# A change to a kernel

A Trainium2 kernel in Tile. Each change is traced through the code before it is run; then its result is given, and at the end why.

## The inputs

From the reference program:

~~~python
D_MODEL = 1024
BATCH = 1
SEQ = 1024
DEPTH = 2
DEC_BATCH = 8
DEC_SEQ = 4
PAST_LEN = 4096
PAGE_SIZE = 128
ATT_HEADS = 8
ATT_KV_HEADS = 2
HEAD_DIM = 64
GROUP = ATT_HEADS // ATT_KV_HEADS
ATT_WIDTH = ATT_HEADS * HEAD_DIM
KV_WIDTH = ATT_KV_HEADS * HEAD_DIM
WINDOW = 128
Q_BLOCK = 128
ROT_DIM = HEAD_DIM // 4
ROPE_THETA = 500000.0
HG_HEADS = 4
HG_DK = 128
HG_DV = 128
HG_KEY_WIDTH = HG_HEADS * HG_DK
HG_VAL_WIDTH = HG_HEADS * HG_DV
HG_CHUNK = 32
MIX_WIDTH = ATT_WIDTH + HG_VAL_WIDTH
IN_WIDTH = ATT_WIDTH + 2 * KV_WIDTH + 2 * HG_KEY_WIDTH + 2 * HG_VAL_WIDTH
D_FF = 4 * D_MODEL
EPS = 1e-6
kernel_name = 'hymba_swa_sink_hgrn2_decoder_step'
_drawn_inputs = setup_inputs
def setup_inputs(seed: int = 0) -> dict:
    key = jax.random.key(seed)
    ks = jax.random.split(key, 16)
    f32 = jnp.float32
    nrm = lambda k, shape: jax.random.normal(k, shape, dtype=f32)
    return {
        'x_prompt': nrm(ks[0], (BATCH, SEQ, D_MODEL)),
        'x_sample': nrm(ks[1], (DEC_BATCH, DEC_SEQ, D_MODEL)),
        'cache_k': nrm(ks[2], (DEPTH, DEC_BATCH, WINDOW, ATT_KV_HEADS, HEAD_DIM)),
        'cache_v': nrm(ks[3], (DEPTH, DEC_BATCH, WINDOW, ATT_KV_HEADS, HEAD_DIM)),
        'state_hgrn': 0.3 * nrm(ks[4], (DEPTH, DEC_BATCH, HG_HEADS, HG_DK, HG_DV)),
        'attn_norm': 1.0 + 0.02 * nrm(ks[5], (DEPTH, D_MODEL)),
        'w_in': nrm(ks[6], (DEPTH, D_MODEL, IN_WIDTH)) * D_MODEL ** -0.5,
        'att_sinks': 0.5 * nrm(ks[7], (DEPTH, ATT_HEADS)),
        'hgrn_lower_bounds': 0.1 * nrm(ks[8], (DEPTH, HG_KEY_WIDTH)),
        'hgrn_out_norm': 1.0 + 0.02 * nrm(ks[9], (DEPTH, HG_DV)),
        'w_o': nrm(ks[10], (DEPTH, MIX_WIDTH, D_MODEL)) * MIX_WIDTH ** -0.5,
        'mlp_norm': 1.0 + 0.02 * nrm(ks[11], (DEPTH, D_MODEL)),
        'w_up': nrm(ks[12], (DEPTH, D_MODEL, D_FF)) * D_MODEL ** -0.5,
        'w_down': nrm(ks[13], (DEPTH, D_FF, D_MODEL)) * D_FF ** -0.5,
        'final_norm': 1.0 + 0.02 * nrm(ks[14], (D_MODEL,)),
    }
def setup_inputs(seed=0):
    import zlib
    import numpy as np
    out = dict(_drawn_inputs(seed))
    spreads = {}
    factors = {'att_sinks': 148.734, 'hgrn_out_norm': 5.361, 'final_norm': 23.164, 'mlp_norm': 4.012}
    for name, (base, spread) in spreads.items():
        noise = np.random.default_rng([zlib.crc32(name.encode()), seed]).standard_normal(out[name].shape)
        drawn = base * np.exp(spread * noise) if base else spread * noise
        out[name] = __import__('jax').numpy.asarray(drawn.astype(out[name].dtype))
    for name, factor in factors.items():
        out[name] = (out[name] * factor).astype(out[name].dtype)
    return out
~~~

## The kernel

This version passes the check below. Parts that the changes do not touch are left out, as marked.

~~~python
import bisect
from contextlib import ExitStack
import concourse.bass as bass
import concourse.tile as tile
from concourse import mybir
from concourse._compat import with_exitstack
F32 = mybir.dt.float32
F32R = mybir.dt.float32r
U8 = mybir.dt.uint8
AF = mybir.ActivationFunctionType
ALU = mybir.AluOpType
AX = mybir.AxisListType
PSUM = bass.MemoryType.PSUM
P = 128
D = 1024
KD = D // P
NP = 1024
NS = 32
T = NP + NS
DEPTH = 2
NB = 8
DFF = 4096
IN_W = 2816
EPS = 1e-6
NEG = -1e30
HALF = [(0, 512), (512, 544)]
CHUNK = [[(0, 512)], [(0, 272), (272, 272)]]
LATENCY = 0.2
MARGIN = 0.0
NPRE = 5
RP = 8
LEVELS = [1, 2, 4, 8, 16, 32, 64]
FG = 4
NG = DFF // (P * FG)
ORDER = [("k", 0), ("v", 0), ("q", 0), ("f", 0), ("h", 0), ("i", 0), ("g", 0), ("q", 1), ("f", 1), ("h", 1),
# ... lines 36 to 43 left out
):
    nc = tc.nc
    TE = nc.tensor
    clock = [0.0]
    ready, used, rings, held = {}, {}, {}, set()
    def key(x):
        return x.tensor.name
    def when(*tiles):
        return max([ready.get(key(t), 0.0) for t in tiles if t is not None] + [0.0])
    def fresh(t, ring, bufs):
        r = rings.setdefault(ring, [])
        if len(r) == bufs:
            old = min((k for k in r if k not in held), key=lambda k: used.get(k, 0.0))
            r.remove(old)
            used[key(t[:, 0:1])] = used.get(old, 0.0)
        r.append(key(t[:, 0:1]))
        return t
    def slot(ring, bufs, i=0):
        r = rings.get(ring, [])
        free = sorted(used.get(k, 0.0) for k in r if k not in held)
        free = [0.0] * (bufs - len(r)) + free
        return free[i] if i < len(free) else 1e9
    def hold(t):
        held.add(key(t[:, 0:1]))
    def drop(t):
        held.discard(key(t[:, 0:1]))
    def touch(t, ins, outs):
        for x in ins:
            used[key(x)] = max(used.get(key(x), 0.0), t)
        for x in outs:
            ready[key(x)] = max(ready.get(key(x), 0.0), t)
            used[key(x)] = max(used.get(key(x), 0.0), t)
    class Engine:
        def __init__(self, eng, cost):
            self.eng, self.cost, self.busy = eng, cost, []
        def place(self, t, d):
            i = bisect.bisect_left(self.busy, (t, t))
            if i and self.busy[i - 1][1] > t:
                t = self.busy[i - 1][1]
            while i < len(self.busy) and self.busy[i][0] < t + d:
                t = max(t, self.busy[i][1])
                i += 1
            self.busy.insert(i, (t, t + d))
            return t + d
        def __getattr__(self, op):
            f = getattr(self.eng, op)
            def call(*args, **kw):
                outs = [x for x in (kw["out"] if "out" in kw else args[0], kw.get("accum_out")) if x is not None]
                ins = [x for k, x in kw.items() if k not in ("out", "accum_out") and hasattr(x, "tensor")]
                t = max([when(*ins)] + [used.get(key(x), 0.0) for x in outs])
                d = self.cost(op, outs[0], kw)
                t = self.place(t, d)
                touch(t + LATENCY, ins, outs)
                return f(*args, **kw)
            return call
    def cols(x):
        n = 1
        for d in x.shape[1:]:
            n *= d
        return n
    table = [None]
    def act_cost(op, out, kw):
        t = 0.1 + 0.83e-3 * cols(out) + (0.18 if "accum_out" in kw else 0.0)
        if kw["func"] in (AF.Exp, AF.Sigmoid, AF.Sqrt) and kw["func"] != table[0]:
            table[0] = kw["func"]
            t += 1.28
        return t
    V = Engine(nc.vector, lambda op, out, kw: 0.06 + cols(out if op != "tensor_reduce" else kw["in_"]) * (
        6.3e-3 if op == "reciprocal" else 0.7e-3 if op in ("tensor_scalar", "tensor_copy") else 1.05e-3))
    S = Engine(nc.scalar, act_cost)
    G = Engine(nc.gpsimd, lambda op, out, kw: 0.05 + cols(out) * (2.3e-3 if op == "tensor_tensor" else 1.37e-3))
    DQ = Engine(nc.sync, None)
    def dma(out, in_):
        t = max(when(in_), used.get(key(out), 0.0))
        d = 0.05 + cols(out) * out.shape[0] * 4 / 3.6e5
        t = DQ.place(t + 1.1, d)
        touch(t + 0.9, [in_], [out])
        nc.sync.dma_start(out=out, in_=in_)
    const = ctx.enter_context(tc.tile_pool(name="const", bufs=1))
    wpool = ctx.enter_context(tc.tile_pool(name="wpool", bufs=2))
    act = ctx.enter_context(tc.tile_pool(name="act", bufs=16))
    psA = ctx.enter_context(tc.tile_pool(name="psA", bufs=2, space=PSUM))
    psM = ctx.enter_context(tc.tile_pool(name="psM", bufs=6, space=PSUM))
    dram = ctx.enter_context(tc.tile_pool(name="dram", bufs=1, space=bass.MemoryType.DRAM))
    ctx.enter_context(tc.manual_schedule(engines={mybir.EngineType.PE}))
    def mx(name="mx"):
        return fresh(psM.tile([P, 512], F32, tag="mx", name=name), "mx", 6)
    def load_const(src, shape, name, dt=F32):
        t = const.tile(list(shape), dt, name=name)
        dma(out=t, in_=src)
        return t
    ones = const.tile([P, P], F32, name="ones")
    V.memset(ones, 1.0)
    eps_t = const.tile([P, 1], F32, name="eps_t")
    V.memset(eps_t, EPS)
    qbd = const.tile([P, 2, 4, 2, 4, 4], F32, name="qbd")
    G.memset(qbd, 0.0)
    carry = const.tile([P, 4, P], F32, name="carry")
    rstd = [const.tile([P, n], F32, name=f"rstd{h}") for h, (_, n) in enumerate(HALF)]
    lmask = const.tile([P, 7 * 128], U8, name="lmask")
    slmask = const.tile([NS, 2, 16], U8, name="slmask")
    xd = [xt] + [dram.tile([KD, P, T], F32, name=f"xd{l}") for l in range(1, DEPTH)]
    mixd = [dram.tile([KD, P, T], F32, name=f"mixd{l}") for l in range(DEPTH)]
    def mm(out, lhsT, rhs, **kw):
        t = cols(rhs) * 4.167e-4 + 0.003 if rhs.dtype == F32R else max(0.21, cols(rhs) * 1.667e-3)
        t *= 0.6 if out.shape[0] == 64 else 1.0
        clock[0] = max(clock[0], when(lhsT, rhs), used.get(key(out), 0.0) if kw["start"] else 0.0) + t
        touch(clock[0] + LATENCY, [lhsT, rhs], [])
        ready[key(out)] = clock[0] + LATENCY
        TE.matmul(out, lhsT, rhs, **kw)
    def tp(out, in_, idn):
        clock[0] = max(clock[0], when(in_), used.get(key(out), 0.0)) + 0.11
        touch(clock[0] + LATENCY, [in_], [])
        ready[key(out)] = clock[0] + LATENCY
        TE.transpose(out, in_, idn)
    class Lane:
        def __init__(self, gens=(), banks=1):
            self.q, self.done, self.need, self.at, self.banks = list(gens), 0, [], 0.0, banks
        @property
        def ready(self):
            return max(self.at, when(*self.need))
        def add(self, gen):
            self.q.append(gen)
        def step(self):
            try:
                need = next(self.q[0])
                self.need, self.at = [], clock[0]
                if isinstance(need, (list, tuple)):
                    self.need = need
                else:
                    self.at += need or 0.0
            except StopIteration:
                self.q.pop(0)
                self.need, self.at = [], clock[0]
                self.done += 1
    att, hg = Lane(banks=2), Lane(banks=2)
    tasks = []
    def spawn(gen):
        tasks.append(Lane([gen]))
        return tasks[-1]
    def run(dense):
        more, at = True, 0.0
        while True:
            t0 = clock[0]
            if more and at <= t0:
                try:
                    at = next(dense) or 0.0
                except StopIteration:
                    more, at = False, 1e9
            for lane in tasks + [att, hg]:
                if lane.q and max(lane.ready + MARGIN, slot("mx", 6, lane.banks - 1)) <= clock[0]:
                    lane.step()
            tasks[:] = [t for t in tasks if t.q]
            waiting = [max(lane.ready + MARGIN, slot("mx", 6, lane.banks - 1)) for lane in tasks + [att, hg] if lane.q]
            if more and at > clock[0]:
                waiting.append(at)
            if not more and not waiting:
                return
            if clock[0] == t0 and waiting:
                clock[0] = max(t0 + 0.05, min(waiting))
    def view(t, offset, *dims):
        a = t[:, 0:1]
        return bass.AP(a.tensor, a.offset + offset, [list(a.ap[0])] + [list(d) for d in dims])
    def split(src, name, tag, pool, shape, scale=None):
        hi = pool.tile(shape, F32R, tag=tag, name=name + "h")
        lo = pool.tile(shape, F32R, tag=tag, name=name + "l")
        sc = 1.0 if scale is None else scale
        S.activation(out=hi, in_=src, func=AF.Identity, scale=sc)
        V.scalar_tensor_tensor(
            out=lo, in0=src, scalar=sc, in1=hi.bitcast(F32), op0=ALU.mult, op1=ALU.subtract)
        return hi, lo
    def load_w(src, kt, cols, lo_eng=None):
        raw = fresh(wpool.tile([P, kt, cols], F32, tag="wraw", name="wraw"), "wraw", 2)
        dma(out=raw, in_=src.rearrange("(k p) c -> p k c", p=P))
        sub = 1024 // kt
        blocks = []
        for s in range(cols // sub):
            piece = raw[:, :, s * sub:(s + 1) * sub]
            hi = fresh(wpool.tile([P, kt, sub], F32R, tag="whi", name="whi", bufs=3), "whi", 3)
            lo = fresh(wpool.tile([P, kt, sub], F32R, tag="wlo", name="wlo", bufs=3), "wlo", 3)
            S.activation(out=hi, in_=piece, func=AF.Copy)
            for k in range(0, kt, kt // 2):
                ks = slice(k, k + kt // 2)
                (lo_eng or G).tensor_tensor(out=lo[:, ks], in0=piece[:, ks], in1=hi[:, ks].bitcast(F32),
                                            op=ALU.subtract)
            for b in range(sub // P):
                blocks.append([(hi[:, k, b * P:(b + 1) * P], lo[:, k, b * P:(b + 1) * P]) for k in range(kt)])
        return blocks
    class Weights:
        def __init__(self):
            self.units, self.where, self.blocks, self.n = [], {}, {}, 0
        def add(self, key, src, kt):
            self.where[key] = len(self.units)
            self.units.append((src, kt))
        def load(self, lo_eng=None):
            src, kt = self.units[self.n]
            self.blocks[self.n] = load_w(src, kt, src.shape[1], lo_eng)
            self.n += 1
        def get(self, key, b):
            u = self.where[key]
            while self.n <= min(u + 1, len(self.units) - 1):
                self.load()
            return self.blocks[u][b]
    wide = [False]
    def dense(w, x, chunk, evac, need=None):
        o, n = chunk
        while True:
            a, m = slot("acc", 2), slot("mx", 6, 0 if wide[0] else 3)
            if min(a, m) <= clock[0]:
                break
            yield min(a, m)
        acc = mx("acc") if a > clock[0] or (wide[0] and m < a) else fresh(
            psA.tile([P, 512], F32, tag="acc", name="acc"), "acc", 2)
        last = len(w) - 1
        per = 1 if n > 300 else 2
        for k, (wh, wl) in enumerate(w):
            xh, xl = x[k]
            for i, (a, b) in enumerate(((wh, xh), (wh, xl), (wl, xh))):
                mm(acc[:, :n], a, b[:, o:o + n], start=(k == 0 and i == 0), stop=(k == last and i == 2))
            if k % per == per - 1 and k < last:
                yield
        while need is not None and not rstd_ok[need]:
            yield
        evac(acc[:, :n], o, n)
        yield
    rstd_ok = [False, False]
    def reciprocal(x):
        n = x.shape[-1]
        for o in range(0, n, n // RP):
            V.reciprocal(out=x[:, o:o + n // RP], in_=x[:, o:o + n // RP])
    class Norm:
        def __init__(self, pool, h, chunks=None, tag="ss"):
            self.pool, self.h, self.chunks, self.tag = pool, h, chunks or CHUNK[h], tag
            self.o, self.n = self.chunks[0][0], sum(n for _, n in self.chunks)
            self.ss = []
            rstd_ok[h] = False
        def add(self, k, x):
            n, ss = self.n, self.ss
            x = x[:, self.o:self.o + n]
            if k < 2:
                ss.append(self.pool.tile([P, 544], F32, tag=self.tag, name="ss", bufs=2)[:, :n])
                S.activation(out=ss[k], in_=x, func=AF.Square)
            else:
                sq = self.pool.tile([P, 544], F32, tag="tmp", name="sq", bufs=3)
                S.activation(out=sq[:, :n], in_=x, func=AF.Square)
                (V if k % 2 else G).tensor_tensor(out=ss[k % 2], in0=ss[k % 2], in1=sq[:, :n], op=ALU.add)
        def finish(self):
            ss, h = self.ss, self.h
            V.tensor_tensor(out=ss[1], in0=ss[0], in1=ss[1], op=ALU.add)
            yield [ss[1]]
            for o, n in self.chunks:
                ps = mx("ssp")
                mm(ps[:, :n], ones, ss[1][:, o - self.o:o - self.o + n], start=True, stop=True)
                S.activation(out=rstd[h][:, o:o + n], in_=ps[:, :n], func=AF.Sqrt, scale=1.0 / D, bias=eps_t)
                reciprocal(rstd[h][:, o:o + n])
            rstd_ok[h] = True
    def make_xg(xt, g, h, k):
        return split(xt[k][h], f"xg{h}", f"A{h}", act, [P, HALF[h][1]], scale=g[:, k:k + 1])
    ipL = tc.tile_pool(name="initL", bufs=1, reuse_waits="tile")
    ipR = tc.tile_pool(name="initR", bufs=1, reuse_waits="tile", side="right")
    pool, poolR = ipL.__enter__(), ipR.__enter__()
    W = Weights()
    up_of, down_reps, unit_of = {}, [2, 3], {}
    for l in range(DEPTH):
        for name, src, cnt in (("in", win, 22), ("o", wo, 8)):
# ... lines 309 to 327 left out
    def x_tiles(pool):
        return [[pool.tile([P, n], F32, name=f"xT{k}_{h}", tag=f"xT{k}_{h}") for h, (_, n) in enumerate(HALF)]
                for k in range(KD)]
    xT0 = x_tiles(poolR)
    def load_x(k, h):
        base, n = HALF[h]
        dma(out=xT0[k][h], in_=xt[k, :, base:base + n])
    load_x(0, 0)
    an_t = load_const(an, [P, DEPTH, KD], "an_t")
    W.load(V)
    load_x(1, 0)
    W.load(V)
    for k in range(2, KD):
        load_x(k, 0)
    W.load()
    for k in range(KD):
        load_x(k, 1)
    mn_t = load_const(mn, [P, DEPTH, KD], "mn_t")
    fn_t = load_const(fn, [P, KD], "fn_t")
# ... lines 347 to 354 left out
    dma(out=lmask, in_=lmask_d)
    dma(out=slmask, in_=slmask_d)
    nsink = const.tile([P, DEPTH, 4, 2], F32, name="nsink")
    V.tensor_scalar(out=nsink, in0=sink_t, scalar1=-1.0, scalar2=None, op0=ALU.mult)
    nsrow = const.tile([P, DEPTH], F32, name="nsrow")
    V.tensor_scalar(out=nsrow, in0=srow_t, scalar1=-1.0, scalar2=None, op0=ALU.mult)
    lb = const.tile([P, DEPTH, 4], F32, name="lb")
    om = const.tile([P, DEPTH, 4], F32, name="om")
    pe = const.tile([P, DEPTH, 4], F32, name="pe")
    pmx = const.tile([P, 4], F32, name="pmx")
    V.tensor_tensor(out=pmx, in0=lb_in[:, 0, :], in1=lb_in[:, 1, :], op=ALU.max)
    for l in range(DEPTH):
        V.tensor_tensor(out=pe[:, l, :], in0=lb_in[:, l, :], in1=pmx, op=ALU.subtract)
    S.activation(out=pe, in_=pe, func=AF.Exp)
    V.tensor_tensor(out=pmx, in0=pe[:, 0, :], in1=pe[:, 1, :], op=ALU.add)
    V.reciprocal(out=pmx, in_=pmx)
    for l in range(DEPTH):
        V.tensor_tensor(out=pe[:, l, :], in0=pe[:, l, :], in1=pmx, op=ALU.mult)
    V.tensor_tensor(out=pmx, in0=pe[:, 0, :], in1=pe[:, 1, :], op=ALU.add)
    for l in range(DEPTH):
        cum = pe[:, 0, :] if l == 0 else pmx
        V.tensor_tensor(out=lb[:, l, :], in0=cum, in1=pe[:, 0, :], op=ALU.subtract)
    V.tensor_scalar(out=lb, in0=lb, scalar1=0.0, scalar2=None, op0=ALU.max)
    V.tensor_scalar(out=om, in0=lb, scalar1=-1.0, scalar2=1.0, op0=ALU.mult, op1=ALU.add)
    def start():
        wide[0] = True
        xg = [[], []]
        pre = [fresh(psA.tile([P, 512], F32, tag="acc", name="acc"), "acc", 2) for _ in range(2)]
        pre += [mx("acc") for _ in range(NPRE - 2)]
        def part(b, k):
            w = W.get(*unit_of[0, "in", 0, b])
            for i, (a, x) in enumerate(((0, 0), (0, 1), (1, 0))):
                mm(pre[b], w[k][a], xg[0][k][x], start=(k == 0 and i == 0), stop=(k == KD - 1 and i == 2))
        def operands(h):
            norm = Norm(pool, h, tag=f"ss{h}")
            for k in range(KD):
                xg[h].append(make_xg(xT0, an_t[:, 0], h, k))
                norm.add(k, xT0[k][h])
            norm = norm.finish()
            next(norm)
            return norm
        norm = operands(0)
        for k in range(KD):
            for b in range(2):
                part(b, k)
        for k in range(KD):
            part(2, k)
        next(norm, None)
        norm = operands(1)
        for b in range(3, NPRE):
            for k in range(KD):
                part(b, k)
        next(norm, None)
        return xg, pre
    def mixer(l, xg, pre):
        hgm = tc.tile_pool(name=f"hg{l}", bufs=1, reuse_waits="tile")
        atm = tc.tile_pool(name=f"att{l}", bufs=1, reuse_waits="tile", side="right")
        poolH, poolA = hgm.__enter__(), atm.__enter__()
        att0, hg0 = att.done, hg.done
        def tile_of(pool):
            def t(tag, bufs=1, shape=None, name=None, dt=F32):
                return fresh(pool.tile(shape or [P, 544], dt, tag=tag, name=name or tag, bufs=bufs), tag, bufs)
            return t
# ... lines 418 to 420 left out
        spilled, free = [[], []], [False, False]
        def split_mix(k, h, t):
            n = HALF[h][1]
            mixhl[h][k] = split(t[:, :n], f"mx{h}", f"A{h}", act, [P, n])
        def load_mix(k, h):
            base, n = HALF[h]
            t = tH("mixH", 2, name="mixL")
            dma(out=t[:, :n], in_=mixd[l][k, :, base:base + n])
            split_mix(k, h, t)
        def spill_mix(k, h, t, n):
            base = HALF[h][0]
            dma(out=mixd[l][k, :, base:base + n], in_=t[:, :n])
        def stored(k, h):
            if free[h]:
                load_mix(k, h)
            else:
                spilled[h].append(k)
        def put_mix(k, h, t):
            if free[h]:
                split_mix(k, h, t)
            else:
                spill_mix(k, h, t, HALF[h][1])
                spilled[h].append(k)
        def set_free(h):
            free[h] = True
            for k in spilled[h]:
                load_mix(k, h)
        def attention(h, m, q):
# ... lines 449 to 498 left out
            def transposes(cc, i):
                pr = prs[cc]
                k0 = 1 if h == 0 and cc == 0 and i == 0 else 0
                tps = mx("tps").rearrange("p (a j t) -> p a j t", a=2, j=2)
                for j in range(2):
                    for a in range(k0, 2):
                        tp(tps[:, a, j, :], pr[j][:, i, a * P:(a + 1) * P], ident)
                pt = tA("pt", 2, [P, 2, 2, P])
                S.activation(out=pt[:, k0:], in_=tps[:, k0:], func=AF.Copy)
                return pt
            def values(cc, i, pt):
                c = 2 * cc + i
                first = h == 0 and c == 0
                for a in range(1 if first else 0, 2):
                    for j in range(2):
                        r = slice(j * 64, (j + 1) * 64)
                        v = vt[:, c, r] if a else vprev[:, 3, r] if c == 0 else vt[:, c - 1, r]
                        mm(ops[r, c * P:(c + 1) * P], v, pt[:, a, j, :], start=(first or a == 0), stop=(a == 1))
            scores(0)
            yield [q]
            scores(1)
            yield prs[0]
            ops = mx("aops")
            hold(ops)
            order = [(0, 0), (0, 1), (1, 0), (1, 1)]
            pt = transposes(*order[0])
            yield [pt]
# ... lines 526 to 529 left out
                yield [pt] + (prs[order[i + 2][0]] if i < 2 else [])
            mf = tA("mixA", 1)
            S.activation(out=mf[:, :512], in_=ops, func=AF.Copy)
            drop(ops)
            if h == 0:
                put_mix(m, h, mf)
            else:
# ... lines 537 to 589 left out
        def hgrn(h, hd, s):
# ... lines 591 to 684 left out
            if h == 1:
                dma(out=nsp[l, hd], in_=ss[:, 3, :])
            yield [ss, at, q]
            ops = mx("hops")
            hold(ops)
            for c in range(4):
                o = ops[:, c * P:(c + 1) * P]
                first = h == 0 and c == 0
                mm(o, hv[:, c, :], at[:, c * P:(c + 1) * P], start=True, stop=first)
                if not first:
                    sp = carry[:, hd, :] if c == 0 else ss[:, c - 1, :]
                    mm(o, sp, q[:, c * P:(c + 1) * P], start=False, stop=True)
            sq = tH("osq")
            S.activation(out=sq[:, 0:512], in_=ops, func=AF.Square)
            parts = [(ops, 0, 512)]
            if h == 1:
                hvs = s["hvs"]
                osp = mx("osp")
                hold(osp)
                mm(osp[:, 0:NS], hvs, ats, start=True, stop=False)
                for g, sg in enumerate(sgs):
                    ve = tH("kt", 1, [P, 4, P], name="ve", dt=F32R)
                    V.tensor_tensor(out=ve, in0=s["vst"].bitcast(F32).unsqueeze(1).to_broadcast([P, 4, P]),
                                    in1=bmask[:, g * 4:(g + 1) * 4].unsqueeze(2).to_broadcast([P, 4, P]),
# ... lines 709 to 718 left out
                                    op=ALU.mult)
                    V.tensor_tensor(out=sg, in0=sg, in1=kvs.rearrange("p (b e) -> p b e", b=4), op=ALU.add)
                    dma(out=nss[l, g * 4:(g + 1) * 4, hd].rearrange("b d e -> d b e"), in_=sg)
                S.activation(out=sq[:, 512:544], in_=osp[:, :NS], func=AF.Square)
                parts.append((osp, 512, NS))
            yield [sq]
            nps = [mx("onp") for _ in parts]
            for np_, (ps, o, w) in zip(nps, parts):
                mm(np_[:, :w], ones, sq[:, o:o + w], start=True, stop=True)
            for np_, (ps, o, w) in zip(nps, parts):
                S.activation(out=sq[:, o:o + w], in_=np_[:, :w], func=AF.Sqrt, scale=1.0 / P, bias=eps_t)
# ... lines 730 to 732 left out
            mf = tH("mixH", 2)
            for ps, o, w in parts:
                V.tensor_tensor(out=mf[:, o:o + w], in0=ps[:, :w], in1=sq[:, o:o + w], op=ALU.mult)
                drop(ps)
            G.tensor_tensor(out=mf[:, :n], in0=mf[:, :n], in1=s["gt"][:, :n], op=ALU.mult)
            put_mix(4 + hd, h, mf)
        for h in range(2):
# ... lines 740 to 814 left out
                def ev(ps, o, w):
                    V.tensor_tensor(out=z[:, o:o + w], in0=ps, in1=rstd[h][:, o:o + w], op=ALU.mult)
# ... lines 817 to 854 left out
                    def chain(h=h, m=m, s=s):
                        yield [s["q"], s["k"]]
                        yield from hgrn(h, m, s)
# ... lines 858 to 867 left out
        def finish_att():
            while att.done - att0 < 8:
                yield
            atm.__exit__(None, None, None)
        def finish_hg():
            while hg.done - hg0 < 8:
                yield
            hgm.__exit__(None, None, None)
        def half1_done():
            while None in mixhl[0]:
                yield
        return finish_att, finish_hg, half1_done, mixhl
    def main():
        xg, pre = start()
        ipR.__exit__(None, None, None)
        ipL.__exit__(None, None, None)
        for l in range(DEPTH):
            finish_att, finish_hg, half1_done, mixhl = yield from mixer(l, xg, pre)
            yield from half1_done()
            yield from finish_att()
            xp_ = tc.tile_pool(name=f"x{l}", bufs=1, reuse_waits="tile", side="right")
            poolX = xp_.__enter__()
            xT = x_tiles(poolX)
            ldt = lambda: poolX.tile([P, 544], F32, tag="tmp", name="xl", bufs=1)
            wide[0] = False
            xg2 = []
            def o_proj(h):
                base, n = HALF[h]
                norm = Norm(poolU, h) if h else None
                for m in range(KD):
                    w = W.get(*unit_of[l, "o", h, m])
                    xl = ldt()
                    dma(out=xl[:, :n], in_=xd[l][m, :, base:base + n])
                    def ev(ps, o, w_):
                        V.tensor_tensor(out=xT[m][h][:, o:o + w_], in0=ps, in1=xl[:, o:o + w_], op=ALU.add)
                    for chunk in CHUNK[h]:
                        yield from dense(w, mixhl[h], chunk, ev)
                    if h:
                        norm.add(m, xT[m][h])
                if h:
                    spawn(norm.finish())
                    xg2.append([make_xg(xT, mn_t[:, l], h, k) for k in range(KD)])
            yield from o_proj(0)
            yield from finish_hg()
            mlp = tc.tile_pool(name=f"mlp{l}", bufs=1, reuse_waits="tile")
# ... lines 913 to 919 left out
            yield from o_proj(1)
            wide[0] = True
            us = {}
            def up(i, hs=(0, 1)):
                if i not in us:
                    us[i] = tuple(poolU.tile([P, T], F32R, tag=t, name=t, bufs=5) for t in ("uh", "ul"))
                uh, ul = us[i]
                w = W.get((l, "up", up_of[i][0]), up_of[i][1])
                for h in hs:
                    base, n = HALF[h]
                    def ev(ps, o, w_):
                        c = slice(base + o, base + o + w_)
                        r = poolU.tile([P, 544], F32, tag="tmp", name="ur", bufs=3)[:, :w_]
                        V.scalar_tensor_tensor(out=r, in0=ps, scalar=0.0, in1=rstd[h][:, o:o + w_],
                                               op0=ALU.max, op1=ALU.mult)
                        S.activation(out=r, in_=r, func=AF.Square)
                        S.activation(out=uh[:, c], in_=r, func=AF.Copy)
                        V.tensor_tensor(out=ul[:, c], in0=r, in1=uh[:, c].bitcast(F32), op=ALU.subtract)
                    for chunk in CHUNK[h]:
                        yield from dense(w, xg2[h], chunk, ev, h)
            def down(g):
                last = g == NG - 1
                xu = [us[g * FG + i] for i in range(FG)]
                cs = [(h, c) for h in range(2) for c in CHUNK[h]]
                order = [(0, m, hc) for m in range(KD) for hc in cs]
                if last and down_reps[l] == 3:
                    order = [(i, m, hc) for i, hc in enumerate(cs) for m in range(KD)]
                elif last:
                    order = [(i, m, hc) for i in range(2) for m in range(KD) for hc in cs if hc[0] == i]
                for rep, m, (h, chunk) in order:
                    base, n = HALF[h]
                    w = W.get((l, "down", g, rep, m // 4), m % 4)
                    def ev(ps, o, w_):
                        V.tensor_tensor(out=xT[m][h][:, o:o + w_], in0=xT[m][h][:, o:o + w_], in1=ps, op=ALU.add)
                    x = [(uh[:, base:base + n], ul[:, base:base + n]) for uh, ul in xu]
                    yield from dense(w, x, chunk, ev)
                    if last:
                        after(h, chunk, m)
            norms = {}
            def after(h, chunk, m):
                o, n = chunk
                c = slice(o, o + n)
                if l < DEPTH - 1:
                    if o + n < HALF[h][1]:
                        return
                    if m == 0:
                        norms[h] = Norm(poolU, h)
                        xg[h] = []
                    xg[h].append(make_xg(xT, an_t[:, l + 1], h, m))
                    norms[h].add(m, xT[m][h])
                    base, n = HALF[h]
                    dma(out=xd[l + 1][m, :, base:base + n], in_=xT[m][h])
                    if m == KD - 1:
                        spawn(norms[h].finish())
                    return
                if m == 0:
                    norms[h, o] = Norm(poolU, h, [chunk])
                norms[h, o].add(m, xT[m][h])
                S.activation(out=xT[m][h][:, c], in_=xT[m][h][:, c], func=AF.Identity, scale=fn_t[:, m:m + 1])
                def fin(norm):
                    yield from norm.finish()
                    t0, per = HALF[h][0] + o, T // n
                    for k0 in range(0, KD, per):
                        y = poolU.tile([P, T], F32, tag="uh", name="y", bufs=5)
                        ks = range(k0, min(k0 + per, KD))
                        for i, k in enumerate(ks):
                            (G if k % 3 == 1 else V).tensor_tensor(
                                out=y[:, i * n:(i + 1) * n], in0=xT[k][h][:, c], in1=rstd[h][:, c], op=ALU.mult)
                        dma(out=yt[k0:ks[-1] + 1, :, t0:t0 + n].rearrange("k p t -> p k t"),
                            in_=y[:, 0:len(ks) * n].rearrange("p (k t) -> p k t", t=n))
                if m == KD - 1:
                    spawn(fin(norms[h, o]))
# ... lines 992 to 997 left out
            for g in range(NG):
# ... lines 999 to 1001 left out
                if g < NG - 1:
                    for i in range(1, FG):
                        yield from up((g + 1) * FG + i)
            wide[0] = False
            while tasks:
                yield
            mlp.__exit__(None, None, None)
            xp_.__exit__(None, None, None)
    run(main())
def _order():
    import numpy as np
    p = np.arange(1024).reshape(2, 4, 128)
    return np.concatenate([p[:, :2], p[:, 2:, ::-1]], axis=1).reshape(-1)
# ... lines 1015 to 1019 left out
    own, rev = np.where(c <= r, 0.0, NEG), np.where(c >= r, 0.0, NEG)
# ... lines 1021 to 1049 left out
    return dict(ident=np.eye(128, dtype=f), amask=amask, smask=smask, lmask=lm.reshape(128, -1), slmask=slm, bmask=bm, cos=cos, sin=sin)
def kernel(**inputs):
# ... lines 1052 to 1059 left out
    cols = []
# ... lines 1061 to 1083 left out
    outs = [("yt", (8, 128, 1056)), ("nkp", (2, 128, 128)), ("nvp", (2, 128, 128)),
            ("nsp", (2, 4, 128, 128)), ("nks", (2, 8, 128, 128)), ("nvs", (2, 8, 128, 128)),
            ("nss", (2, 8, 4, 128, 128))]
    nc = bacc.Bacc("TRN2", target_bir_lowering=False, num_devices=1)
    args = [nc.dram_tensor(k, v.shape, mybir.dt.from_np(v.dtype), kind="ExternalInput").ap()
            for k, v in arrays.items()]
    args += [nc.dram_tensor("o_" + k, s, F32, kind="ExternalOutput").ap() for k, s in outs]
# ... lines 1091 to 1105 left out
~~~

## The check

Each version is built for the chip and then run in the instruction-level simulator with its race detector on. The run must end, and the outputs must be finite and agree with the reference within bounds. A version can fail by a data race, a semaphore race, a deadlock, NaN or inf, wrong values, a read of memory that it has not written, or a refusal by the build. The simulator fills memory that was never written with NaN and refuses most reads of bytes that still belong to an earlier tile. Tile gives a tile its slot at its first write; tiles of one tag take their slots in the order in which the code first writes them, while other ready work may be reordered; a deadlock over slots is found when the kernel is built.

## Change 1, to the kernel above

~~~diff
--- before.py
+++ after.py
@@ -1,4 +1,5 @@
 import bisect
+import heapq
 from contextlib import ExitStack
 import concourse.bass as bass
 import concourse.tile as tile
@@ -27,6 +28,9 @@
 CHUNK = [[(0, 512)], [(0, 272), (272, 272)]]
 LATENCY = 0.2
 MARGIN = 0.0
+LP = 2
+E = mybir.EngineType
+ENGINES = {E.PE, E.Activation, E.DVE, E.Pool, E.SP}
 NPRE = 5
 RP = 8
 LEVELS = [1, 2, 4, 8, 16, 32, 64]
@@ -45,28 +49,29 @@
     nc = tc.nc
     TE = nc.tensor
     clock = [0.0]
-    ready, used, rings, held = {}, {}, {}, set()
+    ready, used, rings = {}, {}, {}
     def key(x):
         return x.tensor.name
     def when(*tiles):
         return max([ready.get(key(t), 0.0) for t in tiles if t is not None] + [0.0])
     def fresh(t, ring, bufs):
         r = rings.setdefault(ring, [])
-        if len(r) == bufs:
-            old = min((k for k in r if k not in held), key=lambda k: used.get(k, 0.0))
-            r.remove(old)
-            used[key(t[:, 0:1])] = used.get(old, 0.0)
         r.append(key(t[:, 0:1]))
+        if len(r) > bufs:
+            used[r[-1]] = used.get(r.pop(0), 0.0)
         return t
     def slot(ring, bufs, i=0):
         r = rings.get(ring, [])
-        free = sorted(used.get(k, 0.0) for k in r if k not in held)
-        free = [0.0] * (bufs - len(r)) + free
-        return free[i] if i < len(free) else 1e9
-    def hold(t):
-        held.add(key(t[:, 0:1]))
-    def drop(t):
-        held.discard(key(t[:, 0:1]))
+        i -= bufs - len(r)
+        return used.get(r[i], 0.0) if i >= 0 else 0.0
+    pending, seq = [], [0]
+    def emit(t, f, args, kw):
+        seq[0] += 1
+        heapq.heappush(pending, (t, seq[0], f, args, kw))
+    def flush(t=1e9):
+        while pending and pending[0][0] <= t:
+            _, _, f, args, kw = heapq.heappop(pending)
+            f(*args, **kw)
     def touch(t, ins, outs):
         for x in ins:
             used[key(x)] = max(used.get(key(x), 0.0), t)
@@ -85,16 +90,19 @@
                 i += 1
             self.busy.insert(i, (t, t + d))
             return t + d
+        def idle(self, t, d):
+            i = bisect.bisect_left(self.busy, (t, t))
+            return not (i and self.busy[i - 1][1] > t) and not (i < len(self.busy) and self.busy[i][0] < t + d)
         def __getattr__(self, op):
             f = getattr(self.eng, op)
             def call(*args, **kw):
                 outs = [x for x in (kw["out"] if "out" in kw else args[0], kw.get("accum_out")) if x is not None]
                 ins = [x for k, x in kw.items() if k not in ("out", "accum_out") and hasattr(x, "tensor")]
-                t = max([when(*ins)] + [used.get(key(x), 0.0) for x in outs])
+                t = max([clock[0], when(*ins)] + [used.get(key(x), 0.0) for x in outs])
                 d = self.cost(op, outs[0], kw)
                 t = self.place(t, d)
                 touch(t + LATENCY, ins, outs)
-                return f(*args, **kw)
+                emit(t - d, f, args, kw)
             return call
     def cols(x):
         n = 1
@@ -114,20 +122,21 @@
     G = Engine(nc.gpsimd, lambda op, out, kw: 0.05 + cols(out) * (2.3e-3 if op == "tensor_tensor" else 1.37e-3))
     DQ = Engine(nc.sync, None)
     def dma(out, in_):
-        t = max(when(in_), used.get(key(out), 0.0))
+        t = max(clock[0], when(in_), used.get(key(out), 0.0))
         d = 0.05 + cols(out) * out.shape[0] * 4 / 3.6e5
         t = DQ.place(t + 1.1, d)
         touch(t + 0.9, [in_], [out])
-        nc.sync.dma_start(out=out, in_=in_)
+        emit(t - d - 1.1, nc.sync.dma_start, (), dict(out=out, in_=in_))
     const = ctx.enter_context(tc.tile_pool(name="const", bufs=1))
     wpool = ctx.enter_context(tc.tile_pool(name="wpool", bufs=2))
     act = ctx.enter_context(tc.tile_pool(name="act", bufs=16))
     psA = ctx.enter_context(tc.tile_pool(name="psA", bufs=2, space=PSUM))
-    psM = ctx.enter_context(tc.tile_pool(name="psM", bufs=6, space=PSUM))
+    psM = ctx.enter_context(tc.tile_pool(name="psM", bufs=4, space=PSUM))
     dram = ctx.enter_context(tc.tile_pool(name="dram", bufs=1, space=bass.MemoryType.DRAM))
-    ctx.enter_context(tc.manual_schedule(engines={mybir.EngineType.PE}))
-    def mx(name="mx"):
-        return fresh(psM.tile([P, 512], F32, tag="mx", name=name), "mx", 6)
+    ctx.enter_context(tc.manual_schedule(engines=ENGINES))
+    def mx(name, own=False):
+        tag, bufs = (name, 1) if own else ("mx", 4)
+        return fresh(psM.tile([P, 512], F32, tag=tag, name=name, bufs=bufs), tag, bufs)
     def load_const(src, shape, name, dt=F32):
         t = const.tile(list(shape), dt, name=name)
         dma(out=t, in_=src)
@@ -150,11 +159,13 @@
         clock[0] = max(clock[0], when(lhsT, rhs), used.get(key(out), 0.0) if kw["start"] else 0.0) + t
         touch(clock[0] + LATENCY, [lhsT, rhs], [])
         ready[key(out)] = clock[0] + LATENCY
+        flush(clock[0])
         TE.matmul(out, lhsT, rhs, **kw)
     def tp(out, in_, idn):
         clock[0] = max(clock[0], when(in_), used.get(key(out), 0.0)) + 0.11
         touch(clock[0] + LATENCY, [in_], [])
         ready[key(out)] = clock[0] + LATENCY
+        flush(clock[0])
         TE.transpose(out, in_, idn)
     class Lane:
         def __init__(self, gens=(), banks=1):
@@ -191,10 +202,11 @@
                 except StopIteration:
                     more, at = False, 1e9
             for lane in tasks + [att, hg]:
-                if lane.q and max(lane.ready + MARGIN, slot("mx", 6, lane.banks - 1)) <= clock[0]:
+                if lane.q and max(lane.ready + MARGIN, slot("mx", 4, lane.banks - 1)) <= clock[0]:
                     lane.step()
             tasks[:] = [t for t in tasks if t.q]
-            waiting = [max(lane.ready + MARGIN, slot("mx", 6, lane.banks - 1)) for lane in tasks + [att, hg] if lane.q]
+            W.pump()
+            waiting = [max(lane.ready + MARGIN, slot("mx", 4, lane.banks - 1)) for lane in tasks + [att, hg] if lane.q]
             if more and at > clock[0]:
                 waiting.append(at)
             if not more and not waiting:
@@ -205,54 +217,71 @@
         a = t[:, 0:1]
         return bass.AP(a.tensor, a.offset + offset, [list(a.ap[0])] + [list(d) for d in dims])
     def split(src, name, tag, pool, shape, scale=None):
-        hi = pool.tile(shape, F32R, tag=tag, name=name + "h")
-        lo = pool.tile(shape, F32R, tag=tag, name=name + "l")
+        hi = fresh(pool.tile(shape, F32R, tag=tag, name=name + "h"), tag, 16)
+        lo = fresh(pool.tile(shape, F32R, tag=tag, name=name + "l"), tag, 16)
         sc = 1.0 if scale is None else scale
         S.activation(out=hi, in_=src, func=AF.Identity, scale=sc)
         V.scalar_tensor_tensor(
             out=lo, in0=src, scalar=sc, in1=hi.bitcast(F32), op0=ALU.mult, op1=ALU.subtract)
         return hi, lo
-    def load_w(src, kt, cols, lo_eng=None):
-        raw = fresh(wpool.tile([P, kt, cols], F32, tag="wraw", name="wraw"), "wraw", 2)
-        dma(out=raw, in_=src.rearrange("(k p) c -> p k c", p=P))
-        sub = 1024 // kt
-        blocks = []
-        for s in range(cols // sub):
-            piece = raw[:, :, s * sub:(s + 1) * sub]
-            hi = fresh(wpool.tile([P, kt, sub], F32R, tag="whi", name="whi", bufs=3), "whi", 3)
-            lo = fresh(wpool.tile([P, kt, sub], F32R, tag="wlo", name="wlo", bufs=3), "wlo", 3)
-            S.activation(out=hi, in_=piece, func=AF.Copy)
-            for k in range(0, kt, kt // 2):
-                ks = slice(k, k + kt // 2)
-                (lo_eng or G).tensor_tensor(out=lo[:, ks], in0=piece[:, ks], in1=hi[:, ks].bitcast(F32),
-                                            op=ALU.subtract)
-            for b in range(sub // P):
-                blocks.append([(hi[:, k, b * P:(b + 1) * P], lo[:, k, b * P:(b + 1) * P]) for k in range(kt)])
-        return blocks
+    LO = [G, V]
     class Weights:
         def __init__(self):
-            self.units, self.where, self.blocks, self.n = [], {}, {}, 0
+            self.units, self.subs, self.first, self.raw, self.parts, self.later = [], [], {}, [], [], []
         def add(self, key, src, kt):
-            self.where[key] = len(self.units)
+            self.first[key] = len(self.subs)
+            self.subs += [(len(self.units), s) for s in range(src.shape[1] * kt // 1024)]
             self.units.append((src, kt))
-        def load(self, lo_eng=None):
-            src, kt = self.units[self.n]
-            self.blocks[self.n] = load_w(src, kt, src.shape[1], lo_eng)
-            self.n += 1
-        def get(self, key, b):
-            u = self.where[key]
-            while self.n <= min(u + 1, len(self.units) - 1):
+        def load(self):
+            src, kt = self.units[len(self.raw)]
+            raw = fresh(wpool.tile([P, kt, src.shape[1]], F32, tag="wraw", name="wraw"), "wraw", 2)
+            dma(out=raw, in_=src.rearrange("(k p) c -> p k c", p=P))
+            self.raw.append(raw)
+        def split(self, engines):
+            j = len(self.parts)
+            u, i = self.subs[j]
+            kt = self.units[u][1]
+            n = 1024 // kt
+            piece = self.raw[u][:, :, i * n:(i + 1) * n]
+            hi = fresh(wpool.tile([P, kt, n], F32R, tag="whi", name="whi", bufs=3), "whi", 3)
+            lo = fresh(wpool.tile([P, kt, n], F32R, tag="wlo", name="wlo", bufs=3), "wlo", 3)
+            self.parts.append((hi, lo))
+            self.later.append((j, [S], 0.95, piece, lambda eng: eng.activation(out=hi, in_=piece, func=AF.Copy)))
+            for k in range(0, kt, kt // LP):
+                ks = slice(k, k + kt // LP)
+                self.later.append((j, engines, 1.07 / LP, hi, lambda eng, ks=ks: eng.tensor_tensor(
+                    out=lo[:, ks], in0=piece[:, ks], in1=hi[:, ks].bitcast(F32), op=ALU.subtract)))
+        def reach(self, j, engines=LO):
+            while len(self.parts) <= min(j, len(self.subs) - 1):
+                while len(self.raw) <= self.subs[len(self.parts)][0]:
+                    self.load()
+                self.split(engines)
+        def pump(self, j=-1):
+            while self.later:
+                i, engines, d, src, op = self.later[0]
+                free = [e for e in engines if when(src) <= clock[0] and e.idle(clock[0], d)]
+                if not free and i > j:
+                    return
+                self.later.pop(0)
+                op((free or engines)[0])
+        def get(self, key, b, ahead=2):
+            j, kt = self.first[key], self.units[self.subs[self.first[key]][0]][1]
+            j, b = j + b * P * kt // 1024, b * P % (1024 // kt)
+            self.reach(j)
+            while len(self.raw) <= min(self.subs[min(j + ahead - 1, len(self.subs) - 1)][0] + 1, len(self.units) - 1):
                 self.load()
-            return self.blocks[u][b]
+            self.reach(j + ahead)
+            self.pump(j + 1)
+            return [tuple(p[:, k, b:b + P] for p in self.parts[j]) for k in range(kt)]
     wide = [False]
     def dense(w, x, chunk, evac, need=None):
         o, n = chunk
         while True:
-            a, m = slot("acc", 2), slot("mx", 6, 0 if wide[0] else 3)
+            a, m = slot("acc", 2), slot("mx", 4) if wide[0] else 1e9
             if min(a, m) <= clock[0]:
                 break
             yield min(a, m)
-        acc = mx("acc") if a > clock[0] or (wide[0] and m < a) else fresh(
+        acc = mx("acc") if m < a else fresh(
             psA.tile([P, 512], F32, tag="acc", name="acc"), "acc", 2)
         last = len(w) - 1
         per = 1 if n > 300 else 2
@@ -281,10 +310,10 @@
             n, ss = self.n, self.ss
             x = x[:, self.o:self.o + n]
             if k < 2:
-                ss.append(self.pool.tile([P, 544], F32, tag=self.tag, name="ss", bufs=2)[:, :n])
+                ss.append(fresh(self.pool.tile([P, 544], F32, tag=self.tag, name="ss", bufs=2), self.tag, 2)[:, :n])
                 S.activation(out=ss[k], in_=x, func=AF.Square)
             else:
-                sq = self.pool.tile([P, 544], F32, tag="tmp", name="sq", bufs=3)
+                sq = fresh(self.pool.tile([P, 544], F32, tag="tmp", name="sq", bufs=3), "tmp", 3)
                 S.activation(out=sq[:, :n], in_=x, func=AF.Square)
                 (V if k % 2 else G).tensor_tensor(out=ss[k % 2], in0=ss[k % 2], in1=sq[:, :n], op=ALU.add)
         def finish(self):
@@ -334,12 +363,16 @@
         dma(out=xT0[k][h], in_=xt[k, :, base:base + n])
     load_x(0, 0)
     an_t = load_const(an, [P, DEPTH, KD], "an_t")
-    W.load(V)
+    W.reach(0, [V])
+    W.pump(0)
     load_x(1, 0)
-    W.load(V)
+    W.reach(1, [V])
+    W.pump(1)
     for k in range(2, KD):
         load_x(k, 0)
     W.load()
+    W.reach(2)
+    W.pump(2)
     for k in range(KD):
         load_x(k, 1)
     mn_t = load_const(mn, [P, DEPTH, KD], "mn_t")
@@ -382,9 +415,10 @@
         pre = [fresh(psA.tile([P, 512], F32, tag="acc", name="acc"), "acc", 2) for _ in range(2)]
         pre += [mx("acc") for _ in range(NPRE - 2)]
         def part(b, k):
-            w = W.get(*unit_of[0, "in", 0, b])
+            w = W.get(*unit_of[0, "in", 0, b], 1 if b < 2 else 2)
             for i, (a, x) in enumerate(((0, 0), (0, 1), (1, 0))):
                 mm(pre[b], w[k][a], xg[0][k][x], start=(k == 0 and i == 0), stop=(k == KD - 1 and i == 2))
+            W.pump()
         def operands(h):
             norm = Norm(pool, h, tag=f"ss{h}")
             for k in range(KD):
@@ -518,8 +552,7 @@
             yield [q]
             scores(1)
             yield prs[0]
-            ops = mx("aops")
-            hold(ops)
+            ops = mx("aops", 1)
             order = [(0, 0), (0, 1), (1, 0), (1, 1)]
             pt = transposes(*order[0])
             yield [pt]
@@ -530,7 +563,6 @@
                 yield [pt] + (prs[order[i + 2][0]] if i < 2 else [])
             mf = tA("mixA", 1)
             S.activation(out=mf[:, :512], in_=ops, func=AF.Copy)
-            drop(ops)
             if h == 0:
                 put_mix(m, h, mf)
             else:
@@ -685,8 +717,7 @@
             if h == 1:
                 dma(out=nsp[l, hd], in_=ss[:, 3, :])
             yield [ss, at, q]
-            ops = mx("hops")
-            hold(ops)
+            ops = mx("hops", 1)
             for c in range(4):
                 o = ops[:, c * P:(c + 1) * P]
                 first = h == 0 and c == 0
@@ -700,7 +731,6 @@
             if h == 1:
                 hvs = s["hvs"]
                 osp = mx("osp")
-                hold(osp)
                 mm(osp[:, 0:NS], hvs, ats, start=True, stop=False)
                 for g, sg in enumerate(sgs):
                     ve = tH("kt", 1, [P, 4, P], name="ve", dt=F32R)
@@ -719,8 +749,9 @@
                                     op=ALU.mult)
                     V.tensor_tensor(out=sg, in0=sg, in1=kvs.rearrange("p (b e) -> p b e", b=4), op=ALU.add)
                     dma(out=nss[l, g * 4:(g + 1) * 4, hd].rearrange("b d e -> d b e"), in_=sg)
+                S.activation(out=q[:, 512:544], in_=osp[:, :NS], func=AF.Copy)
                 S.activation(out=sq[:, 512:544], in_=osp[:, :NS], func=AF.Square)
-                parts.append((osp, 512, NS))
+                parts.append((q[:, 512:544], 512, NS))
             yield [sq]
             nps = [mx("onp") for _ in parts]
             for np_, (ps, o, w) in zip(nps, parts):
@@ -733,7 +764,6 @@
             mf = tH("mixH", 2)
             for ps, o, w in parts:
                 V.tensor_tensor(out=mf[:, o:o + w], in0=ps[:, :w], in1=sq[:, o:o + w], op=ALU.mult)
-                drop(ps)
             G.tensor_tensor(out=mf[:, :n], in0=mf[:, :n], in1=s["gt"][:, :n], op=ALU.mult)
             put_mix(4 + hd, h, mf)
         for h in range(2):
@@ -868,10 +898,12 @@
         def finish_att():
             while att.done - att0 < 8:
                 yield
+            flush()
             atm.__exit__(None, None, None)
         def finish_hg():
             while hg.done - hg0 < 8:
                 yield
+            flush()
             hgm.__exit__(None, None, None)
         def half1_done():
             while None in mixhl[0]:
@@ -879,7 +911,9 @@
         return finish_att, finish_hg, half1_done, mixhl
     def main():
         xg, pre = start()
+        flush()
         ipR.__exit__(None, None, None)
+        flush()
         ipL.__exit__(None, None, None)
         for l in range(DEPTH):
             finish_att, finish_hg, half1_done, mixhl = yield from mixer(l, xg, pre)
@@ -888,7 +922,7 @@
             xp_ = tc.tile_pool(name=f"x{l}", bufs=1, reuse_waits="tile", side="right")
             poolX = xp_.__enter__()
             xT = x_tiles(poolX)
-            ldt = lambda: poolX.tile([P, 544], F32, tag="tmp", name="xl", bufs=1)
+            ldt = lambda: fresh(poolX.tile([P, 544], F32, tag="tmp", name="xl", bufs=1), "xl", 1)
             wide[0] = False
             xg2 = []
             def o_proj(h):
@@ -922,14 +956,14 @@
             us = {}
             def up(i, hs=(0, 1)):
                 if i not in us:
-                    us[i] = tuple(poolU.tile([P, T], F32R, tag=t, name=t, bufs=5) for t in ("uh", "ul"))
+                    us[i] = tuple(fresh(poolU.tile([P, T], F32R, tag=t, name=t, bufs=5), t, 5) for t in ("uh", "ul"))
                 uh, ul = us[i]
-                w = W.get((l, "up", up_of[i][0]), up_of[i][1])
+                w = W.get((l, "up", up_of[i][0]), up_of[i][1], 1 if i < 2 else 2)
                 for h in hs:
                     base, n = HALF[h]
                     def ev(ps, o, w_):
                         c = slice(base + o, base + o + w_)
-                        r = poolU.tile([P, 544], F32, tag="tmp", name="ur", bufs=3)[:, :w_]
+                        r = fresh(poolU.tile([P, 544], F32, tag="tmp", name="ur", bufs=3), "tmp", 3)[:, :w_]
                         V.scalar_tensor_tensor(out=r, in0=ps, scalar=0.0, in1=rstd[h][:, o:o + w_],
                                                op0=ALU.max, op1=ALU.mult)
                         S.activation(out=r, in_=r, func=AF.Square)
@@ -955,7 +989,7 @@
                     yield from dense(w, x, chunk, ev)
                     if last:
                         after(h, chunk, m)
-            norms = {}
+            norms, ys = {}, []
             def after(h, chunk, m):
                 o, n = chunk
                 c = slice(o, o + n)
@@ -976,11 +1010,13 @@
                     norms[h, o] = Norm(poolU, h, [chunk])
                 norms[h, o].add(m, xT[m][h])
                 S.activation(out=xT[m][h][:, c], in_=xT[m][h][:, c], func=AF.Identity, scale=fn_t[:, m:m + 1])
+                if not ys:
+                    ys.extend(fresh(poolU.tile([P, T], F32, tag=t, name="y", bufs=5), t, 5) for t in ("uh", "ul"))
                 def fin(norm):
                     yield from norm.finish()
                     t0, per = HALF[h][0] + o, T // n
                     for k0 in range(0, KD, per):
-                        y = poolU.tile([P, T], F32, tag="uh", name="y", bufs=5)
+                        y = ys[k0 // per % 2]
                         ks = range(k0, min(k0 + per, KD))
                         for i, k in enumerate(ks):
                             (G if k % 3 == 1 else V).tensor_tensor(
@@ -1005,9 +1041,12 @@
             wide[0] = False
             while tasks:
                 yield
+            flush()
             mlp.__exit__(None, None, None)
+            flush()
             xp_.__exit__(None, None, None)
     run(main())
+    flush()
 def _order():
     import numpy as np
     p = np.arange(1024).reshape(2, 4, 128)
~~~

### Trace

1. The hunks, in order.
   - `heapq`, `LP`, `E` and `ENGINES` are added. The hold/drop set goes. `fresh` becomes a first-in ring, and `slot` reads that ring.
   - `emit`/`flush` queue every non-PE instruction by modelled start.
   - `Engine` and `dma` start no earlier than `clock[0]`.
   - psM goes from 6 shared banks to 4, plus own tags `aops` and `hops`. All five engines are in manual order.
   - `mm`/`tp` flush before issue. `run` calls `W.pump()`.
   - `Weights` is rewritten over `wraw` 2, `whi` 3, `wlo` 3.
   - `A0/A1`, `ss`, `tmp`, `xl`, `uh`, `ul` enter the rings.
   - `osp` is copied to `q[:, 512:544]`. `y` becomes two tiles. Flushes precede pool exits.

2. PSUM space. `psM` holds `mx` 4 banks, `aops` 1, `hops` 1, and psA holds 2, giving 8. The Trainium skill's PSUM page gives 8 banks of 2 KiB, and a [128, 512] fp32 tile is one bank. Calls `mx("aops", 1)` and `mx("hops", 1)` set `own`; every other printed call shares. The sum is exact and fits.

3. Can a reader be issued ahead of its writer? An engine op starts at `max([clock[0], when(*ins)] + [used...])`. Its push key is `t - d`, while its outputs become ready at `t + LATENCY`. A reader's key is therefore larger. Equal keys fall back to `seq`. A DMA is keyed at `t - d - 1.1`, still at or after its dependence time, because `place` never moves earlier.

4. The PE is issued at once. `clock[0] = max(clock[0], when(lhsT, rhs), ...) + t`, then `flush(clock[0])`, then `TE.matmul`. The writers' keys lie below `when`, so all are issued first. With `start=True` the old readers lie below `used[key(out)]`; `tp` does the same. `start=False` continues a group already opened. A V or S read of PSUM starts at `ready[key(out)]` and is pushed after the matmul call. True dependences keep their order.

5. After a full `flush()`, a later call may get a smaller key than something already issued. It has no modelled dependence on that thing, or its key would be larger. Data order holds, and Tile still draws the semaphores from the issued order.

6. Weights, first trips. `W.reach(0, [V])` loads raw 0, makes hi/lo 0 and queues one S copy and two subtracts with `ks` of kt//2. `pump(0)` has `i > j` false for 0, so it issues all three. Sub 1 and sub 2 follow likewise. `hi`, `lo` and `piece` belong to each call of `split`, and `ks` is bound by default, so late running does not swap tiles.

7. `part(0,k)` and `part(1,k)` alternate. With ahead 1, `get` of sub 1 reaches sub 2, so three slots hold 0, 1, 2. `part(2,0)` reaches 4: hi 3 takes slot 0 and hi 4 takes slot 1. All matmuls on subs 0 and 1 are issued by then. The same argument explains `1 if i < 2 else 2` for `up`.

8. Middle trip with ahead 2: `get(j)` loads unit(j+1)+1, which replaces unit(j+1)-1, whose subs are at most j. Were they already read? The previous get ended with `pump(j + 1)`, which for j-1 is `pump(j)`. The DMA on SP therefore does not precede the readers of its slot.

9. Block index for down: kt = 4, so a sub is 256 columns. b = 3 gives j + 3*128*4//1024 = j+1, and 384 % 256 = 128, the second half. For kt = 8, b = 5 gives j+5 and offset 0. At the end, `reach` clamps at `len(self.subs) - 1` and loads clamp at `len(self.units) - 1`.

10. Start holds pre[2..4] in three mx banks. `ssp` for half 0 takes the fourth. Half 1 needs two more, and the model pops pre[2] and pre[3] although they are live. Does this corrupt or lock? Slots are given by Tile at first write, from those free. The passing version's `held` skipping implies that live tiles are passed over. The first half-1 `ssp` takes the half-0 bank, freed by its Sqrt. The second waits for the first's Sqrt on S, which depends only on the already issued matmul and the preceding S queue. No S op before it needs the second `ssp`. No cycle is visible; the model is merely optimistic.

11. After start, the evacuation of pre happens in left-out lines (817 to 854), so whether the mixer's first mx users precede it cannot be read. No printed line puts one ahead.

12. `osp`: hold is removed, and it lives in the shared ring. Its last readers are now `S.activation(out=q[:, 512:544], ...)` and the Square, both called before `yield [sq]`, so it no longer spans the `onp` allocation. `q` is a 544-column tile paired in `mm(o, sp, q[...])` with fp32 `carry`. The write covers sample columns after the group's matmuls were issued, and `ps[:, :w]` with w = 32 addresses exactly those columns. `ops` spans the yield, but owns `hops`; the next `hops` comes after this lane's final multiply. `aops` is read by S before its generator ends. The loop part in 709 to 718 is not printed.

13. Norm tiles under fixed S order: a new `ss` may be created before the old `ss[1]` is read by the `ssp` matmul in a spawned task. `fresh` then copies a stale time. S would stall at the second Square until PE reaches that matmul. The matmul needs the earlier squares, their sums on V and G, `V.tensor_tensor(out=ss[1], ...)` and a free `mx` bank. PE work in between needs V evacuations; V blocks only from the k = 3 add onward, and several banks remain. The task's modelled delay is a few µs, against about 1.4 µs per 272-column block. A cycle would need the task to lag many blocks, so this remains a small deadlock risk.

14. `ys`: one fp32 `uh` and one `ul` tile are made while four of five slots hold the last group. The fifth belonged to the preceding group, whose down matmuls are issued. Chunk 512 gives per = 2, and 272 gives per = 3, 816 columns, within 1056. Reuse of a `y` is write after DMA read on one tile, which both `used` and Tile order. Each DMA reads only columns just written.

15. Other rings: `xl` is read by `ev` before the next `ldt()`. `A{h}` gets 16 new tiles only once the earlier 16 are consumed, as far as printed. `tmp` 3 matches its pool. Pool exits each have `flush()` before them, and the last `flush()` follows `run`. `later` touches only `wpool`, and every sub used is pumped by `get`.

16. Weighing. No printed line gives a certain fault. The riskiest new access is a matmul reading a tile whose writer sits in `pending`; `flush(clock[0])` after `when(lhsT, rhs)` closes it. If it fails, a slot deadlock (steps 10, 11, 13) is most likely. The forecast is a pass.

Verdict before the run: it passes the check (chance of passing: 74 in 100).

### Result

The version passed the check.

## Why change 1 passed

A near version deadlocked:

~~~text
DeadlockException: Deadlock detected!
Tile y_23113 (needed by I-23203, InstTensorTensor from kernel.py::81) is waiting for a slot of tag 'uh' of pool 'mlp1' (bufs=5); all of that tag's slots are held by uh_21981, uh_22438, uh_22531, uh_22629, y_23111.
If the tiles on a line above must be live at the same time, raise bufs= for their tag or give some of them another tag.
  line 1141, in kernel: with tile.TileContext(nc) as tc:
~~~

From that version to this one (the hunks that bear on the fault; 16 others are left out):

~~~diff
--- before.py
+++ after.py
@@ -57,19 +57,12 @@
     def fresh(t, ring, bufs):
         r = rings.setdefault(ring, [])
-        if len(r) == bufs:
-            old = min((k for k in r if k not in held), key=lambda k: used.get(k, 0.0))
-            r.remove(old)
-            used[key(t[:, 0:1])] = used.get(old, 0.0)
         r.append(key(t[:, 0:1]))
+        if len(r) > bufs:
+            used[r[-1]] = used.get(r.pop(0), 0.0)
         return t
     def slot(ring, bufs, i=0):
         r = rings.get(ring, [])
-        free = sorted(used.get(k, 0.0) for k in r if k not in held)
-        free = [0.0] * (bufs - len(r)) + free
-        return free[i] if i < len(free) else 1e9
-    def hold(t):
-        held.add(key(t[:, 0:1]))
-    def drop(t):
-        held.discard(key(t[:, 0:1]))
+        i -= bufs - len(r)
+        return used.get(r[i], 0.0) if i >= 0 else 0.0
     pending, seq = [], [0]
     def emit(t, f, args, kw):
@@ -982,7 +975,4 @@
                 last = g == NG - 1
                 xu = [us[g * FG + i] for i in range(FG)]
-                if last:
-                    for t in sum(xu, ()):
-                        hold(t)
                 cs = [(h, c) for h in range(2) for c in CHUNK[h]]
                 order = [(0, m, hc) for m in range(KD) for hc in cs]
@@ -1000,7 +990,5 @@
                     if last:
                         after(h, chunk, m)
-                for t in sum(xu, ()):
-                    drop(t)
-            norms = {}
+            norms, ys = {}, []
             def after(h, chunk, m):
                 o, n = chunk
@@ -1023,10 +1011,11 @@
                 norms[h, o].add(m, xT[m][h])
                 S.activation(out=xT[m][h][:, c], in_=xT[m][h][:, c], func=AF.Identity, scale=fn_t[:, m:m + 1])
+                if not ys:
+                    ys.extend(fresh(poolU.tile([P, T], F32, tag=t, name="y", bufs=5), t, 5) for t in ("uh", "ul"))
                 def fin(norm):
                     yield from norm.finish()
                     t0, per = HALF[h][0] + o, T // n
                     for k0 in range(0, KD, per):
-                        tag = ("uh", "ul")[k0 // per % 2]
-                        y = fresh(poolU.tile([P, T], F32, tag=tag, name="y", bufs=5), tag, 5)
+                        y = ys[k0 // per % 2]
                         ks = range(k0, min(k0 + per, KD))
                         for i, k in enumerate(ks):
~~~

The place most likely to break is the output tail. The first half is one 512-column chunk, the second half, of 544 columns, is cut into two 272-column chunks, and the `fin` of each of the first two chunks needs `y` buffers while the last group's four `uh` and four `ul` tiles are still needed by later `down` matmuls. With `bufs=5`, one slot per tag is left.

The near version called `poolU.tile` for every `k0`, so one `fin` asked for a second `uh` slot. Its message shows this: `y_23113` waits while four `uh` tiles and `y_23111` hold all five. The write I-23203 needs a slot that does not come free. In fixed engine order, work queued behind such a write can be what the releases need. The message does not name the rest of that cycle, so this part is likely only.

Here `if not ys:` makes one `uh` and one `ul` tile, and `y = ys[k0 // per % 2]` reuses them. Reuse is a write after a DMA read of the same tile, which Tile orders, and it asks for no slot. The deciding slot rule comes from the message.

The starting kernel also made a `uh` tile per `k0`, but only PE was in `manual_schedule`, so other engines' ready work could be reordered.

On a chip. No chip run of this version is shown, and a pass in the simulator leaves that open.

The trace in hindsight. The forecast was right. Step 14 decided it: one `y` per tag in the single free slot, then reuse without a new slot; the near message confirms the count of four held plus one. It did not say that a `y` tile per `k0` would lock. Step 13 is false in one detail: with S stalled at the second Square, V does not block "only from the k = 3 add onward". In layer 0, `after` calls `make_xg` for m = 2 first, and its `V.scalar_tensor_tensor` reads a `hi` that S writes behind that Square. The weight copies of `Weights.split` also run on S, so PE work needs more than V evacuations. Step 11 rested on left-out lines, and steps 12 and 15 did so in part; step 13 left its deadlock risk to a guess about task lag. The clean build settles the slot doubts of steps 10, 11 and 13 for this program.

To carry over. When a change puts all engines in a fixed order, count the slots each tag has left while older tiles still await readers, and check whether a loop asks for new tiles or reuses ones already placed.
